# A change to a kernel

A Trainium2 kernel in raw Bass. Each change is traced through the code before it is run; then its result is given, and at the end why.

## The inputs

From the reference program:

~~~python
D_MODEL = 1024
BATCH = 1
SEQ = 256
DEPTH = 1
RET_HEADS = 8
RET_HEAD_DIM = 64
RET_WIDTH = RET_HEADS * RET_HEAD_DIM
RET_CHUNK = 128
MLA_HEADS = 8
MLA_NOPE_DIM = 64
MLA_ROPE_DIM = 32
MLA_V_DIM = 64
MLA_Q_RANK = 256
MLA_KV_RANK = 128
MLA_WIDTH = MLA_HEADS * MLA_V_DIM
MIX_WIDTH = RET_WIDTH + MLA_WIDTH
IN_WIDTH = 4 * RET_WIDTH + MLA_Q_RANK + MLA_KV_RANK + MLA_ROPE_DIM
D_FF = 2816
CONV_WIDTH = 3
Q_BLOCK = 128
ROPE_BASE = 10000.0
EPS = 1e-6
ATTN_GROUPS = ((128, 1), (512, 4), (2048, 16))
ATTN_HEADS_PER_GROUP = 8
ATTN_HEAD_DIM = 64
ATTN_BLOCK = 128
N_ATTN_HEADS = len(ATTN_GROUPS) * ATTN_HEADS_PER_GROUP
ATTN_QKV_WIDTH = 3 * N_ATTN_HEADS * ATTN_HEAD_DIM
ATTN_OUT = ATTN_HEADS_PER_GROUP * ATTN_HEAD_DIM
GLA_HEADS = 4
GLA_DK = D_MODEL // 2
GLA_DV = D_MODEL
GLA_HK = GLA_DK // GLA_HEADS
GLA_HV = GLA_DV // GLA_HEADS
GLA_GATE_RANK = 16
GLA_TAU = 16.0
GLA_CHUNK = 64
D_FF_2 = 4 * D_MODEL
N_BRANCHES = 2
D_IN = sum(_IN_SIZES)
def setup_inputs(seed=0):
    out = dict(first_inputs(seed))
    for name, value in second_inputs(seed + 1).items():
        if name != "x":
            out[name + "_2"] = value
    return out
def setup_inputs(seed=0):
    import zlib
    import numpy as np
    out = dict(_drawn_inputs(seed))
    spreads = {}
    factors = {'ret_gn_w': 5.306,
     'mla_q_norm_w': 8.0,
     'mla_kv_norm_w': 8.0,
     'ffn_norm_w': 3.346,
     'conv_b': 6.606,
     'norm1_g_2': 3.893,
     'attn_q_norm_g_2': 8.0,
     'attn_k_norm_g_2': 8.0,
     'gla_gate_bias_2': 4.11,
     'gla_out_norm_g_2': 8.0,
     'branch_gate_bias_2': 4.026,
     'norm2_g_2': 3.252}
    for name, (base, spread) in spreads.items():
        noise = np.random.default_rng([zlib.crc32(name.encode()), seed]).standard_normal(out[name].shape)
        drawn = base * np.exp(spread * noise) if base else spread * noise
        out[name] = __import__('jax').numpy.asarray(drawn.astype(out[name].dtype))
    for name, factor in factors.items():
        out[name] = (out[name] * factor).astype(out[name].dtype)
    return out
~~~

## The kernel

This version passes the check below. Parts that the changes do not touch are left out, as marked.

~~~python
from collections import namedtuple
from contextlib import ExitStack
import numpy as np
import concourse.bass as bass
from concourse import mybir
P = 128
F32 = mybir.dt.float32
F32R = mybir.dt.float32r
I32 = mybir.dt.int32
ALU = mybir.AluOpType
ACT = mybir.ActivationFunctionType
AX = mybir.AxisListType
TOKENS, D = 256, 1024
TT = TOKENS // P
KT = D // P
EPS = 1e-6
RAW, RING = 3, 4
HALF = 1024
RH, RD = 8, 64
RW = RH * RD
MH, NOPE, PE_D, MV = 8, 64, 32, 64
QK = NOPE + PE_D
QR, KVR = 256, 128
FF1 = 2816
CH1 = FF1 // 256
AH, AG, AD = 8, 3, 64
DIL = (1, 4, 16)
GH, GK, GV = 4, 128, 256
# ... lines 29 to 31 left out
AW = AG * AH * AD
# ... lines 33 to 37 left out
FAR = 1e30
LEVELS = 7
VEC = {}
# ... lines 41 to 57 left out
def constants():
# ... lines 59 to 72 left out
    for a in range(TT):
        keys = (a + 1) * P
        d = a * P + i[:, None] - np.arange(keys)[None, :]
        for g, dil in enumerate(DIL):
# ... lines 77 to 87 left out
M_ATT = M_IN2 + 9
M_R = M_ATT + 6 * AG
M_GATE = M_R + 4
M_BR = M_GATE + 8
M_OUT2 = M_BR + 6
# ... lines 93 to 99 stand in the diff
TWO_PI = (6.28125, 0.0019350051879882812, 3.0199159819e-07)
MAGIC = 1.5 * 2 ** 23
ROOT_GUESS = 0x5F3759DF
def slab_table(w):
    def rows(x, k0, k1, c0, c1):
        return x[k0 * P:k1 * P, c0:c1].rearrange("(k p) c -> p k c", p=P)
    def chunk(x, c0, c1):
        return [(rows(x, k, k + 4, c0, c1), 2 * (c1 - c0), 0) for k in (0, 4)]
    w_in, w_in_2 = w.w_in[0], w.w_in_2[0]
    one = chunk(w_in, 2048, 2464) + chunk(w_in, 0, 512) + chunk(w_in, 512, 1024)
    one += [(rows(w.w_uq[0], 0, 2, 0, 768), 768, 0), (rows(w.w_ukv[0], 0, 1, 0, 1024), 512, 0)]
# ... lines 111 to 114 left out
    two = chunk(w_in_2, GQ0, GQ0 + 512) + chunk(w_in_2, GK0, GK0 + 512)
    two += [(rows(w_in_2, 0, KT, GA0, GA0 + 16), 64, 0)]
    two += chunk(w_in_2, GV0, GV0 + 512) + chunk(w_in_2, GV0 + 512, GV0 + 1024)
    for g in range(AG):
        for part in range(3):
            two += chunk(w_in_2, part * AW + g * 512, part * AW + g * 512 + 512)
    for c in (GR0, GR0 + 512):
# ... lines 122 to 130 stand in the diff
    return {**dict(enumerate(one)), **{M_IN2 + n: t for n, t in enumerate(two)}}
def ffn_columns(m):
    if m < M_IN2:
        return 0 if m == M_IN2 - 1 or m >= M_FF1 + 2 and (m - M_FF1 - 2) % 3 == 2 else 256
    return 0 if m == M_END - 1 or (m > M_FF2 and (m - M_FF2) % 2 == 0) else 256
SEMAPHORES = (
    "x_in first_x0 first_x1 first_x2 first_x3 first_w0 first_w1 first_w2 act_warm ident_in pos_in consts_in vecs_in fw_in gate_up_in levels_in dil_in out_stored "
    "hi_done lo_done mm_done acc_free0 acc_free1 "
    "act_chain dve_chain pool_chain "
    "ssq inverse_rms x_scaled x_turned h_hi_done h_lo_done x_added x_tiles tile_done "
    "trig_arg trig latent_scaled latents_turned latents_hi latents_lo "
    "mla_q_ready mla_k_ready mla_q_turned mla_k_turned mla_qT mla_kT mla_scores mla_masked mla_exp "
    "mla_turned mla_pt mla_pv mla_o "
    "ret_roped ret_q_turned ret_k_turned ret_qT ret_kT ret_scores ret_masked ret_o_head ret_copied "
# ... lines 145 to 155 stand in the diff
def two_blocks_kernel(nc, w, consts, out):
    with ExitStack() as ctx:
        def sb(name, shape, dt=F32):
            return ctx.enter_context(nc.sbuf_tensor(name, shape, dt))
        bank = ctx.enter_context(nc.psum_tensor("bank", [P, 8, 512], F32))
        raw = sb("raw", [P, RAW, 2 * HALF])
        w_hi = sb("w_hi", [P, RING, HALF], F32R)
        w_lo = sb("w_lo", [P, RING, HALF], F32R)
        h_hi = sb("h_hi", [P, KT, TOKENS], F32R)
        h_lo = sb("h_lo", [P, KT, TOKENS], F32R)
        a_hi = sb("a_hi", [P, 12, TOKENS], F32R)
        a_lo = sb("a_lo", [P, 12, TOKENS], F32R)
# ... lines 168 to 172 left out
        st = sb("stats", [P, 96])
        arena = sb("arena", [P, 26016])
        s = Semaphores(*[ctx.enter_context(nc.semaphore(n)) for n in SEMAPHORES])
        raw_in = [ctx.enter_context(nc.semaphore(f"raw_in{r}")) for r in range(RAW)]
        acc_free = (s.acc_free0, s.acc_free1)
        first_x = (s.first_x0, s.first_x1, s.first_x2, s.first_x3)
        first_w = (s.first_w0, s.first_w1, s.first_w2)
# ... lines 180 to 185 stand in the diff
                n *= d
            v = arena[:, at:at + n]
            if len(dims) == 2:
                return v.rearrange("p (a b) -> p a b", b=dims[1])
            if len(dims) == 3:
                return v.rearrange("p (a b c) -> p a b c", b=dims[1], c=dims[2])
            if len(dims) == 4:
                return v.rearrange("p (a b c d) -> p a b c d", b=dims[1], c=dims[2], d=dims[3])
            return v
        def column(name, k=0):
            r = VEC[name][0] + k
            return vec[:, r:r + 1]
        def flat(v):
            return v.rearrange("p a b -> p (a b)")
# ... lines 200 to 204 left out
        def pair(c, width=512):
            return bank[:, 2 * (c % 2):2 * (c % 2) + 2, 0:width]
# ... lines 207 to 222 left out
        r_row = area(2048, TOKENS)
# ... lines 224 to 239 left out
        run = area(7168, GH * TOKENS)
        z = area(8192, GH * TOKENS)
        g_in = area(9216, GH, TT, P)
        resets = area(9216, GH * TOKENS)
        g_cross = area(10240, GH, P)
        levels = area(10752, LEVELS + 1, P)
        paT = area(11776, TOKENS)
        gate_up = area(12032, GH * GK)
        a_tok = area(12576, 2, TT, 512)
        aqT = area(14624, 4 * AG, TOKENS)
        akT = area(17696, 4 * AG, TOKENS)
        av = area(20768, TT, AW)
        asq = area(23840, TT, 512)
# ... lines 253 to 263 stand in the diff
        def turn(dst, src, rows=P):
            return nc.tensor.transpose(dst, src, ident[0:rows, 0:rows])
        block = ctx.enter_context(nc.Block())
        @block.sync
        def _(sp):
            def load_slab(slot, m, dst, src):
                if not isinstance(m, int) or m >= RAW:
                    sp.wait_ge(s.lo_done, m * 2 - 2 * RAW + 2)
                sp.dma_start(dst, src).then_inc(raw_in[slot], 16)
            def load(m):
                src = table[m][0]
                _, k, c = src.shape
                load_slab(m % RAW, m, raw[:, m % RAW, 0:k * c].rearrange("p (k c) -> p k c", c=c), src)
# ... lines 277 to 311 left out
            sp.wait_ge(s.mm_done, 2 * M_FF1)
            sp.dma_start(fw, w.final_norm_w.rearrange("(o d) -> o d", o=1).to_broadcast([P, D])).then_inc(s.fw_in, 16)
# ... lines 314 to 318 left out
            sp.dma_start(dil, consts[:, C_DIL:C_LEVEL]).then_inc(s.dil_in, 16)
# ... lines 320 to 335 left out
        def _(gp):
            steps = 0
            def link(ins):
                nonlocal steps
                steps += 1
                ins.then_inc(s.pool_chain, 1)
                gp.wait_ge(s.pool_chain, steps)
# ... lines 343 to 354 left out
        def _(pe):
            def passes(dst, l_hi, l_lo, r_hi, r_lo, start, stop):
                nc.tensor.matmul(dst, l_hi, r_hi, start=start, stop=False)
                nc.tensor.matmul(dst, l_hi, r_lo, start=False, stop=False)
                return nc.tensor.matmul(dst, l_lo, r_hi, start=False, stop=stop)
            LAST = "last"
            def half_rows(n, width, k0, kn, lhs, accs, first, last, ready=None, i=None):
                q = n % RING
                pe.wait_ge(s.lo_done, n + 1 if i is None else i * 12 + n + 1)
# ... lines 364 to 397 left out
            def half_columns(n, kn, c, dst, lhs, i=None, ready=None):
                q = n % RING
                pe.wait_ge(s.lo_done, n + 1 if i is None else i * 12 + n + 1)
                for t in range(c):
                    for k in range(kn):
                        if ready:
                            ready(k)
                        at = (k * c + t) * P
                        wh, wl = w_hi[:, q, at:at + P], w_lo[:, q, at:at + P]
                        ins = passes(dst[:, t * TOKENS:(t + 1) * TOKENS], wh, wl, lhs[0][:, k, :], lhs[1][:, k, :],
                                     k == 0, k == kn - 1)
                ins.then_inc(s.mm_done, 1)
            def turn_x(src, added, banks=(4, 5, 6, 7)):
                for a in range(TT):
                    added(a)
                    for k in range(KT):
                        ins = turn(bank[:, banks[k // 2], k % 2 * TOKENS + a * P:k % 2 * TOKENS + (a + 1) * P],
                                   src[:, a, k * P:(k + 1) * P])
                        if a == 1 and k % 2 == 1:
                            ins.then_inc(s.x_turned, 1)
            def turn_tiles(count, src, done, banks=(4, 5, 6, 7), free=None):
                for k in range(count):
                    b = banks[k // 2]
                    if k % 2 == 0 and free:
                        free(k // 2)
                    for a in range(TT):
                        at = k % 2 * TOKENS + a * P
                        ins = turn(bank[:, b, at:at + P], src(a, k))
                    if k % 2 == 1 or k == count - 1:
                        ins.then_inc(done, 1)
# ... lines 428 to 552 left out
            turn_x(xn, lambda a: pe.wait_ge(s.x_scaled, a + 1))
# ... lines 554 to 567 left out
            pe.wait_ge(s.acc_free0, 6)
            ff1_up(n1, 0, None, 0, ready)
            pe.wait_ge(s.acc_free1, 5)
# ... lines 571 to 583 left out
            turn_x(x, lambda a: pe.wait_ge(s.x_tiles, 2 + a), IN2_BANKS)
# ... lines 585 to 587 left out
            pe.wait_ge(s.acc_free1, 6)
            pe.wait_ge(s.inverse_rms, 2)
            for f in range(2):
                q = (n2 + 8 + f) % RING
                pe.wait_ge(s.lo_done, n2 + 9 + f)
# ... lines 593 to 595 left out
                ins.then_inc(s.mm_done, 1)
# ... lines 597 to 601 left out
            pe.wait_ge(s.acc_free1, 7)
# ... lines 603 to 609 left out
            pe.wait_ge(s.acc_free0, 7)
# ... lines 611 to 626 left out
            def level(t):
                q_, k_ = (gqT, gkT) if t == 8 else (qe, ke)
                pe.wait_ge(s.gla_qe, min(t + 1, 8))
                if t == 0:
                    pe.wait_ge(s.row_taken, 1)
                else:
                    pe.wait_ge(s.gla_taken, t)
# ... lines 634 to 642 left out
                ins.then_inc(s.gla_level, 1)
            for t in range(3 * AG + 2):
                chunk_rows(n2 + 18 + 4 * t, C_ATT + t, 512, h, halves=(0, 1))
                if 2 <= t < 3 * AG + 2 and (t - 2) % 3 < 2:
# ... lines 647 to 650 left out
            pe.wait_ge(s.gla_taken, 9)
            pe.wait_ge(s.att_T, 2 * AG)
            for a in range(TT):
                for hd in range(GH):
                    o = bank[:, 4 + 2 * a + hd // 2, hd % 2 * GV:(hd % 2 + 1) * GV]
                    v = [gv[:, t, hd * GV:(hd + 1) * GV] for t in range(TT)]
                    if a == 1:
# ... lines 658 to 748 stand in the diff
                    pe.wait_ge(s.up_relu, j0 - 2 if i is None else i * 3 + j0 - 2)
                for f in range(2):
                    half_columns(n + f, KT, 1, bank[:, b, f * TOKENS:(f + 1) * TOKENS], h, i, ready if f == 0 else None)
            n3 = 2 * M_FF2
# ... lines 753 to 764 left out
        def _(act):
            chain = [0]
            def link(ins):
                chain[0] += 1
                ins.then_inc(s.act_chain, 1)
                act.wait_ge(s.act_chain, chain[0])
            def split_hi(n, size, cols, i=None):
# ... lines 772 to 777 left out
                if i is not None or n >= RING:
                    act.wait_ge(s.mm_done, n - RING + 1 if i is None else i * 12 + n - RING + 1)
# ... lines 780 to 782 left out
                nc.scalar.copy(dst, raw_half(m % RAW, half, size, cols)).then_inc(s.hi_done, 1)
            def hi(*ns, i=None):
                for n in ns:
                    _, size, cols = table[n // 2] if n // 2 in table else (None, HALF, ffn_columns(n // 2))
                    split_hi(n, size, cols, i)
            def evacuate(dst, src, c, mm, func=ACT.Copy, rms=None):
                act.wait_ge(s.mm_done, mm)
# ... lines 790 to 794 left out
                ins.then_inc(acc_free[c % 2], 1)
            def mean_squares():
                for a in range(TT):
                    ins = nc.scalar.activation(xn[:, a, :], x[:, a, :], ACT.Square, scale=D ** -0.5,
                                               accum_out=st[:, a:a + 1])
                ins.then_inc(s.ssq, 1)
            def turned_hi(dst, at, count, turned, before, gain, done, banks=(4, 5, 6, 7)):
                for k in range(count):
                    if k % 2 == 0:
                        act.wait_ge(turned, before + k // 2 + 1)
                    ins = nc.scalar.activation(dst[:, at + k, :], bank[:, banks[k // 2], k % 2 * 256:k % 2 * 256 + 256],
                                               ACT.Copy, scale=gain(k))
                    if k % 2 == 1 or k == count - 1:
                        ins.then_inc(done, 1)
# ... lines 809 to 824 left out
            act.wait_ge(s.acc_free0, 1)
            for a in range(TT):
                nc.scalar.activation(xn[:, a, 0:QR], proj[:, a, 2048:2304], ACT.Square, scale=QR ** -0.5,
                                     accum_out=st[:, 4 + a:5 + a])
            for a in range(TT):
                ins = nc.scalar.activation(xn[:, a, QR:QR + KVR], proj[:, a, 2304:2432], ACT.Square,
                                           scale=KVR ** -0.5, accum_out=st[:, 6 + a:7 + a])
# ... lines 832 to 850 left out
            for b in range(2):
                act.wait_ge(s.ret_q_turned, b + 1)
                nc.scalar.copy(flat(rqT[:, 2 * b:2 * b + 2, :]), bank[:, 4 + b, :]).then_inc(s.ret_qT, 1)
            hi(22, 23)
            evacuate(proj[:, :, 1024:1536], pair(7), 7, 20, rms=2)
            for r in range(4):
                act.wait_ge(s.mla_q_turned, r + 1)
                nc.scalar.activation(flat(mqT[0:QK, 2 * r:2 * r + 2, :]), bank[0:QK, 4 + r, :], ACT.Copy,
                                     scale=-QK ** -0.5).then_inc(s.mla_qT, 1)
# ... lines 860 to 864 left out
            for hd in range(MH + 1):
                if hd == 2:
                    act.wait_ge(s.ret_centred, 1)
                    nc.scalar.activation(xn[:, :, 0:512], proj[:, :, 0:512], ACT.Square,
                                         scale=RD ** -0.5).then_inc(s.ret_sq, 1)
                if hd == 6:
                    turned_hi(a_hi, 0, 4, s.mixed_turned, 0, lambda k: column("ret_gn_w", k), s.mixed_hi, (2, 3))
                if hd < MH:
                    act.wait_ge(s.mla_masked, hd + 1)
                    for a in range(TT):
                        row = sT[:, hd % 2, 0:P] if a == 0 else sT[:, hd % 2, P:3 * P]
                        at = 2 * hd + a
                        ins = nc.scalar.activation(row, row, ACT.Exp, scale=-1.0, bias=st[:, 16 + at:17 + at],
                                                   accum_out=st[:, 32 + at:33 + at])
# ... lines 879 to 891 left out
            for half in range(2):
                for a in range(TT):
                    if half == 1:
                        act.wait_ge((s.x_tiles, s.acc_free0)[a], (1, 6)[a])
                    cols = slice(half * 512, half * 512 + 512)
                    at = a + 10 * half
                    ins = nc.scalar.activation(xn[:, a, cols], x[:, a, cols], ACT.Square, scale=D ** -0.5,
                                               accum_out=st[:, at:at + 1])
# ... lines 900 to 902 left out
            def taps(j, e, v):
                for f in range(2):
                    t = 22 * v + f
                    bias, scale = VEC["conv_b"][0] + t, CW2 + t
                    ins = nc.scalar.activation(
                        conv[:, v, e, f * 256:f * 256 + 256], bank[:, 2 * e + v, f * 256:f * 256 + 256], ACT.Identity,
                        bias=vec[:, bass.ds(j * 2 + bias, 1)] if not isinstance(j, int) else
                        vec[:, 2 * j + bias:2 * j + bias + 1],
                        scale=vec[:, bass.ds(j * 2 + scale, 1)] if not isinstance(j, int) else
                        vec[:, 2 * j + scale:2 * j + scale + 1])
                ins.then_inc(s.taps, 1)
            def ff1_chunk(j, e, mm, split1, split2, split3):
                act.wait_ge(s.mm_done, mm)
                taps(j, e, 0)
                split1()
                act.wait_ge(s.mm_done, mm + 2)
# ... lines 919 to 923 left out
                nc.scalar.copy(flat(a_hi[:, 2 * e:2 * e + 2, :]), act1[:, e, :]).then_inc(s.act_hi_done, 1)
# ... lines 925 to 950 left out
            nc.scalar.activation(gqT.rearrange("p (b h) t -> p b (h t)", b=2), bank[:, 4:6, :], ACT.Copy,
                                 scale=GK ** -0.5).then_inc(s.gla_qT, 1)
            for hd in range(GH):
                ins = nc.scalar.activation(z[:, hd * TOKENS:(hd + 1) * TOKENS],
                                           bank[:, 6 + hd // 2, hd % 2 * TOKENS:(hd % 2 + 1) * TOKENS], ACT.Identity,
                                           bias=column("gla_gate_bias_2", hd))
# ... lines 957 to 963 left out
            nc.scalar.activation(soft, soft, ACT.Ln, bias=1.0).then_inc(s.gla_soft, 1)
            hi(n2 + 19, n2 + 20, n2 + 21)
            evacuate(gv[:, :, 512:1024], pair(C_GLA + 4), C_GLA + 4, n2 + 18, rms=8)
            def level_decay(t):
                act.wait_ge(s.gla_diff, t + 1)
                nc.scalar.activation(z, z, ACT.Exp, scale=1.0 / 16).then_inc(s.gla_e, 1)
            def heads_out(t):
# ... lines 971 to 973 left out
                nc.scalar.activation(dst.rearrange("p (b k) t -> p b (k t)", b=2), bank[:, 6:8, :], ACT.Copy,
                                     scale=column(("attn_q_norm_g_2", "attn_k_norm_g_2")[t % 3])).then_inc(s.att_T, 1)
            for t in range(3 * AG + 2):
# ... lines 977 to 981 left out
                g, part = t // 3, t % 3
# ... lines 983 to 985 left out
                else:
                    dst = av[:, :, g * 512:g * 512 + 512] if part == 2 else a_tok[:, part]
                    evacuate(dst, pair(C_ATT + t), C_ATT + t, n + 4, rms=8)
                    if part < 2:
                        nth = 2 * g + part
                        c = C_ATT + t
                        act.wait_ge(acc_free[c % 2], c // 2 + 1)
                        if nth >= 1:
                            act.wait_ge(s.att_ms, nth)
                        nc.scalar.activation(asq, a_tok[:, part], ACT.Square, scale=AD ** -0.5).then_inc(
                            s.att_squared, 1)
                if t <= LEVELS:
                    level_decay(t)
# ... lines 999 to 1053 stand in the diff
            hi(*range(n + 16, n + 24))
            turned_hi(h_hi, 0, KT, s.x_turned, 8, lambda k: column("norm2_g_2", k), s.h_hi_done)
            mean_squares()
            def ff2_chunk(j, e, mm, split1, split2):
                act.wait_ge(s.mm_done, mm)
# ... lines 1059 to 1061 left out
                nc.scalar.copy(flat(a_hi[:, 2 * e:2 * e + 2, :]), square2[:, e, :]).then_inc(s.up_hi, 1)
# ... lines 1063 to 1075 left out
        def _(dve):
            chain = [0]
            def link(ins):
                chain[0] += 1
                ins.then_inc(s.dve_chain, 1)
                dve.wait_ge(s.dve_chain, chain[0])
            def lo(*ns, i=None):
                for n in ns:
                    _, size, cols = table[n // 2] if n // 2 in table else (None, HALF, ffn_columns(n // 2))
                    dve.wait_ge(s.hi_done, n + 1 if i is None else i * 12 + n + 1)
                    dst, h = w_lo[:, n % RING, 0:size], w_hi[:, n % RING, 0:size].bitcast(F32)
                    if cols:
                        dst = dst.rearrange("p (k c) -> p k c", c=cols // 2)
                        h = h.rearrange("p (k c) -> p k c", c=cols // 2)
                    nc.vector.tensor_tensor(dst, raw_half(n // 2 % RAW, n % 2, size, cols), h, ALU.subtract).then_inc(
                        s.lo_done, 1)
# ... lines 1092 to 1095 left out
            def inverse_root(v, src=None, done=None, count=None):
# ... lines 1097 to 1105 left out
                if done is not None:
                    ins.then_inc(done, 1)
                    dve.wait_ge(done, count)
# ... lines 1109 to 1111 left out
            def turned_lo(dst, dst_hi, at, count, hi_done, before, gain, done, banks=(4, 5, 6, 7)):
                for k in range(count):
                    if k % 2 == 0:
                        dve.wait_ge(hi_done, before + k // 2 + 1)
                    ins = nc.vector.scalar_tensor_tensor(
                        dst[:, at + k, :], bank[:, banks[k // 2], k % 2 * 256:k % 2 * 256 + 256], gain(k),
                        dst_hi[:, at + k, :].bitcast(F32), ALU.mult, ALU.subtract)
                    if k % 2 == 1 or k == count - 1:
                        ins.then_inc(done, 1)
# ... lines 1121 to 1268 left out
            for hd in range(MH):
# ... lines 1270 to 1274 left out
                for a in range(TT):
                    at, cols = 16 + 2 * hd + a, slice(0, P) if a == 0 else slice(P, 3 * P)
# ... lines 1277 to 1327 left out
            def ff1_chunk(j, e, split1, split2, split3):
# ... lines 1329 to 1336 left out
                nc.vector.tensor_tensor(flat(a_lo[:, 2 * e:2 * e + 2, :]), act1[:, e, :],
                                        flat(a_hi[:, 2 * e:2 * e + 2, :]).bitcast(F32), ALU.subtract).then_inc(
# ... lines 1339 to 1351 left out
            def add_down(nth, mm, done, inverse_ms=None):
                for a in range(TT):
                    dve.wait_ge((s.tile_done, s.mm_done)[a], (nth, mm)[a])
# ... lines 1355 to 1359 left out
                    ins.then_inc(done, 1)
# ... lines 1361 to 1391 left out
            nc.vector.tensor_copy(r_row, bank[:, 4, 0:TOKENS]).then_inc(s.row_taken, 1)
# ... lines 1393 to 1410 left out
            for t in range(3 * AG + 2):
                n = n2 + 18 + 4 * t
                lo(n + 4, n + 5)
                if 1 <= t <= LEVELS + 1:
                    dve.wait_ge(s.gla_e, t)
                    nc.vector.tensor_tensor(flat(qe), flat(gqT), z, ALU.mult)
                    nc.vector.tensor_tensor(flat(ke), flat(gkT), z, ALU.mult).then_inc(s.gla_qe, 1)
                if 1 <= t <= 3 * AG and (t - 1) % 3 < 2:
                    over_rms(t - 1)
                if t <= LEVELS:
                    if t >= 1:
                        dve.wait_ge(s.gla_qe, t)
# ... lines 1423 to 1425 left out
                if heads:
# ... lines 1427 to 1431 left out
                    nc.vector.tensor_reduce(v, asq.rearrange("p a (h c) -> p a h c", c=AD), AX.X,
                                            ALU.add).then_inc(s.att_ms, 1)
# ... lines 1434 to 1436 left out
                if 1 <= t <= 9:
                    dve.wait_ge(s.gla_level, t)
                if t == 1:
                    nc.vector.tensor_copy(flat(g_cross), bank[:, 4, :]).then_inc(s.gla_taken, 1)
                elif 2 <= t <= 9:
                    lv = LEVELS if t == 9 else LEVELS - t + 1
                    mask = levels[:, lv:lv + 1, :].bitcast(I32).to_broadcast([P, 8, P])
# ... lines 1444 to 1519 stand in the diff
            lo(n + 14, n + 15)
            mixed(3, n + 12)
            lo(*range(n + 16, n + 20))
            add_chunk(C_OUT2, C_OUT2, 2 * M_OUT2 + 4)
            lo(n + 20, n + 21)
            add_tile(C_OUT2 + 1, C_OUT2, 0, 3, s.x_tiles)
            add_tile(C_OUT2 + 1, C_OUT2, 1, 2 * M_OUT2 + 8, s.acc_free0)
            turned_lo(h_lo, h_hi, 0, KT, s.h_hi_done, 11, lambda k: column("norm2_g_2", k), s.h_lo_done)
            lo(n + 22, n + 23)
            dve.wait_ge(s.ssq, 6)
            link(nc.vector.tensor_scalar(st[:, 2:4], st[:, 0:2], EPS, None, ALU.add))
            nc.vector.reciprocal(st[:, 2:4], st[:, 2:4])
            def ff2_chunk(j, e, split1, split2):
# ... lines 1533 to 1537 left out
                nc.vector.tensor_tensor(flat(a_lo[:, 2 * e:2 * e + 2, :]), square2[:, e, :],
                                        flat(a_hi[:, 2 * e:2 * e + 2, :]).bitcast(F32), ALU.subtract).then_inc(
# ... lines 1540 to 1575 left out
~~~

## The check

Each version is built for the chip and then run in the instruction-level simulator with its race detector on. The run must end, and the outputs must be finite and agree with the reference within bounds. A version can fail by a data race, a semaphore race, a deadlock, NaN or inf, wrong values, a read of memory that it has not written, or a refusal by the build. The simulator fills memory that was never written with NaN and refuses most reads of bytes that still belong to an earlier tile.

## Change 1, to the kernel above

~~~diff
--- before.py
+++ after.py
@@ -93,7 +93,7 @@
 M_FF2 = M_OUT2 + 4
 M_END = M_FF2 + 2 * CH2
 C_OUT, C_GLA, C_ATT, C_R = 9, 11, 16, 25
-C_GATE, C_BR, C_OUT2 = 27, 31, 35
+C_OUT2 = 29
 PARTS = ("x", "x_turned", "positions", "w_in", "w_uq", "w_ukv", "w_out", "w_up", "w_down", "final_norm_w", "w_in_2",
          "gla_gate_up_2", "w_attn_branch_2", "w_gla_branch_2", "w_out_2", "w_ff_up_2", "w_ff_down_2", "vectors")
 Parts = namedtuple("Parts", PARTS)
@@ -122,9 +122,9 @@
         two += chunk(w_in_2, c, c + 512)
     for c in range(GG0, GG0 + 2048, 256):
         two += [(rows(w_in_2, 0, KT, c, c + 256), HALF, 256)]
-    for c in (0, 512):
-        two += [(rows(w.w_attn_branch_2[0], 0, 4, c, c + 512), HALF, 512)]
-        two += [(rows(w.w_gla_branch_2[0], 0, KT, q, q + 256), HALF, 256) for q in (c, c + 256)]
+    attn = [(rows(w.w_attn_branch_2[0], 0, 4, c, c + 512), HALF, 512) for c in (0, 512)]
+    gla = [(rows(w.w_gla_branch_2[0], 0, KT, c, c + 256), HALF, 256) for c in (0, 256, 512, 768)]
+    two += gla[0:2] + attn + gla[2:4]
     for c in (0, 512):
         two += chunk(w.w_out_2[0], c, c + 512)
     assert len(two) == M_FF2 - M_IN2
@@ -145,11 +145,11 @@
     "ret_centred ret_sq ret_y mixed_turned mixed_hi mixed_lo "
     "taps tap1 gate_conv val_conv gate_silu act_ready act_hi_done act_lo_done "
     "gla_turned gla_qT gla_kT pa_done row_done row_taken gla_logits gla_z  gla_soft gla_diff "
-    "gla_e gla_qe gla_level gla_taken gla_o gla_go gla_ssq gla_ready gate_done "
+    "gla_e gla_qe gla_level gla_taken gla_o gla_go gla_ssq gla_ready gate_free gate_done "
     "go_turned go_hi go_lo "
     "att_squared att_ms root_guessed root_found att_scaled att_turned att_T "
-    "att_scores att_masked att_exp att_turnedp att_pt att_pv att_o oa_turned oa_hi oa_lo "
-    "mix_ready mix_hi mix_lo "
+    "att_scores att_masked att_exp att_normed att_turnedp att_pt att_pv oa_hi oa_lo "
+    "mix_taken mix_ready mix_hi mix_lo "
     "up_relu up_square up_hi up_lo"
 ).split()
 Semaphores = namedtuple("Semaphores", SEMAPHORES)
@@ -180,6 +180,7 @@
         table = slab_table(w)
         IN2_BANKS = (0, 1, 4, 5)
         UQ_BANKS, UKV_BANKS = (2, 4), (6, 0)
+        MIX_BANKS = ((6, 4), (7, 5), (2, 3), (0, 1))
         def area(at, *dims):
             n = 1
             for d in dims:
@@ -253,11 +254,10 @@
         dil = area(24864, 9 * P)
         go = area(5120, TT, GH * GV)
         silu_r = area(0, TT, GH * GV)
-        go_squares = area(3072, TT, GH * GV)
+        go_squares = area(23840, GH * GV)
         gates = (area(3072, KT, TOKENS), area(7168, KT, TOKENS))
         p = area(9216, 2, 6 * P)
         ppT = area(10752, 2, 6 * P)
-        oa = area(23840, TT, 512)
         mix = area(12576, 2, 2, 512)
         relu2 = area(3072, 3, 512)
         square2 = area(4608, 3, 512)
@@ -658,91 +658,105 @@
                         nc.tensor.matmul(o, g_cross[:, hd, :], v[0], start=True, stop=False)
                     ins = nc.tensor.matmul(o, g_in[:, hd, a, :], v[a], start=a == 0, stop=True)
                 ins.then_inc(s.gla_o, 1)
-            def fill(f):
-                c = C_GATE + f // 4
-                if f % 4 == 0:
-                    pe.wait_ge(acc_free[c % 2], c // 2)
-                t = f % 4
-                half_columns(2 * M_GATE + f, KT, 1, bank[:, 2 * (c % 2) + t // 2, t % 2 * TOKENS:(t % 2 + 1) * TOKENS], h)
-            def att_score(u):
-                a, i = u // AH, u % AH
+            filled = [0]
+            def fill(parts):
+                for _ in range(parts):
+                    f, part = filled[0] // 4, filled[0] % 4
+                    filled[0] += 1
+                    n, j = 2 * M_GATE + f, f // 2
+                    if part == 0:
+                        pe.wait_ge(s.lo_done, n + 1)
+                        if f == 0:
+                            pe.wait_ge(s.acc_free1, 13)
+                        elif f % 2 == 0 and j >= 2:
+                            pe.wait_ge(s.gate_free, j - 1)
+                    acc = bank[:, 2 + j % 2, f % 2 * TOKENS:(f % 2 + 1) * TOKENS]
+                    for k in (2 * part, 2 * part + 1):
+                        wh, wl = w_hi[:, n % RING, k * P:(k + 1) * P], w_lo[:, n % RING, k * P:(k + 1) * P]
+                        ins = passes(acc, wh, wl, h_hi[:, k, :], h_lo[:, k, :], k == 0, k == KT - 1)
+                    if part == 3:
+                        ins.then_inc(s.mm_done, 1)
+            def att_score(v):
+                a, k0 = v // 4, v % 4
                 keys = (a + 1) * P
-                r = i % 2 * AD
-                if u >= 1:
-                    pe.wait_ge(s.att_masked, u)
+                if v == 0:
+                    pe.wait_ge(s.acc_free0, 14)
+                    pe.wait_ge(s.gla_go, 2)
+                else:
+                    pe.wait_ge(s.att_masked, 2 * v)
                 for g in range(AG):
-                    k = g * 4 + i // 2
-                    at = (4 + u % 2) * 512 + g * keys if a == 0 else 4 * 512 + g * keys
-                    ins = nc.tensor.matmul(bank[:, at // 512, at % 512:at % 512 + keys],
-                                           aqT[r:r + AD, k, a * P:(a + 1) * P], akT[r:r + AD, k, 0:keys],
-                                           start=True, stop=True)
+                    k, at = g * 4 + k0, g * keys
+                    for e in range(2):
+                        r = e * AD
+                        ins = nc.tensor.matmul(bank[:, 4 * e + at // 512, at % 512:at % 512 + keys],
+                                               aqT[r:r + AD, k, a * P:(a + 1) * P], akT[r:r + AD, k, 0:keys],
+                                               start=True, stop=True)
                 ins.then_inc(s.att_scores, 1)
             def att_turn(u, part):
-                done = u if u < AH else AH + 2 * (u - AH)
+                done = (u if u < AH else AH + 2 * (u - AH)) + part
                 if part == 0:
-                    pe.wait_ge(s.att_exp, u + 1)
-                if done + part >= 1:
-                    pe.wait_ge(s.att_pt, done + part)
+                    pe.wait_ge(s.att_normed, u + 1)
+                if done >= 1:
+                    pe.wait_ge(s.att_pt, done)
                 for b in range(3):
                     at = (3 * part + b) * P
                     ins = turn(bank[:, 6, b * P:(b + 1) * P], p[:, u % 2, at:at + P])
                 ins.then_inc(s.att_turnedp, 1)
-            def att_value(u):
-                a, i = u // AH, u % AH
+            def att_value(v):
+                a, k0 = v // 4, v % 4
+                u = 2 * v + 1
                 pe.wait_ge(s.att_pt, u + 1 if a == 0 else AH + 2 * (u - AH) + 2)
-                if u == AH:
-                    pe.wait_ge(s.att_o, 1)
-                o = bank[:, 7, i * AD:(i + 1) * AD]
+                if v == 4:
+                    pe.wait_ge(s.oa_lo, 1)
                 n = AG * (a + 1)
                 for b in range(n):
                     g, t = b // (a + 1), b % (a + 1)
-                    ins = nc.tensor.matmul(o, ppT[:, u % 2, b * P:(b + 1) * P],
-                                           av[:, t, g * 512 + i * AD:g * 512 + (i + 1) * AD], start=b == 0, stop=b == n - 1)
+                    for e in range(2):
+                        c = g * 512 + (2 * k0 + e) * AD
+                        ins = nc.tensor.matmul(bank[e * AD:(e + 1) * AD, 7, k0 * P:(k0 + 1) * P], av[:, t, c:c + AD],
+                                               ppT[:, e, b * P:(b + 1) * P], start=b == 0, stop=b == n - 1)
                 ins.then_inc(s.att_pv, 1)
-            fill(0)
-            pe.wait_ge(s.gla_go, 2)
+            fill(4)
             att_score(0)
-            fill(1)
-            for u in range(2 * AH):
-                if 0 < u < 2 * AH - 1:
-                    fill(u + 1)
-                att_turn(u, 0)
-                if u + 1 < 2 * AH:
-                    att_score(u + 1)
-                if u > 0:
-                    att_value(u - 1)
-                if u >= AH:
-                    att_turn(u, 1)
-            att_value(2 * AH - 1)
-            pe.wait_ge(s.gla_ready, 1)
-            pe.wait_ge(s.att_masked, 2 * AH)
-            turn_tiles(4, lambda a, k: go[:, a, k * P:(k + 1) * P], s.go_turned, (4, 5))
-            pe.wait_ge(s.att_o, 2)
-            turn_tiles(4, lambda a, k: oa[:, a, k * P:(k + 1) * P], s.oa_turned, (6, 7))
-            turn_tiles(4, lambda a, k: go[:, a, 512 + k * P:640 + k * P], s.go_turned, (4, 5),
-                       lambda b: pe.wait_ge(s.go_lo, b + 1))
+            fill(4)
+            for v in range(AH):
+                parts = v // 4 + 1
+                for u in (2 * v, 2 * v + 1):
+                    for part in range(parts):
+                        att_turn(u, part)
+                        if u % 2 == 0 or part < parts - 1:
+                            fill(3 - parts)
+                if v + 1 < AH:
+                    att_score(v + 1)
+                else:
+                    pe.wait_ge(s.gla_ready, 1)
+                    pe.wait_ge(s.att_masked, 2 * AH)
+                    turn_tiles(4, lambda a, k: go[:, a, k * P:(k + 1) * P], s.go_turned, (4, 5))
+                fill(2 if parts == 2 else 3)
+                if v + 1 == AH:
+                    turn_tiles(4, lambda a, k: go[:, a, 512 + k * P:640 + k * P], s.go_turned, (0, 1))
+                att_value(v)
+                fill(2)
             b0 = 2 * M_BR
-            for e in range(2):
-                if e == 0:
-                    pe.wait_ge(s.oa_lo, 2)
-                for t in range(2):
-                    c = C_BR + 2 * e + t
-                    pe.wait_ge(acc_free[c % 2], c // 2)
-                    half_columns(b0 + 6 * e + t, 4, 2, bank[:, 2 * (c % 2), :], (a_hi, a_lo))
-                if e == 0:
-                    pe.wait_ge(s.go_lo, 4)
-                for t in range(2):
-                    c = C_BR + 2 * e + t
-                    for f in range(2):
-                        half_columns(b0 + 6 * e + 2 + 2 * t + f, KT, 1,
-                                     bank[:, 2 * (c % 2) + 1, f * TOKENS:(f + 1) * TOKENS],
-                                     (a_hi[:, 4:12, :], a_lo[:, 4:12, :]))
+            oa_both, go_both = (a_hi, a_lo), (a_hi[:, 4:12, :], a_lo[:, 4:12, :])
+            def gla_branch(n, q):
+                for f in range(2):
+                    half_columns(n + f, KT, 1, bank[:, MIX_BANKS[q][1], f * TOKENS:(f + 1) * TOKENS], go_both)
+            pe.wait_ge(s.go_lo, 4)
+            gla_branch(b0, 0)
+            gla_branch(b0 + 2, 1)
+            pe.wait_ge(s.oa_lo, 2)
+            pe.wait_ge(s.gate_free, 8)
+            for q in range(4):
+                half_columns(b0 + 4 + q, 4, 2, bank[:, MIX_BANKS[q][0], :], oa_both)
+            gla_branch(b0 + 8, 2)
+            gla_branch(b0 + 10, 3)
             for c in range(2):
                 mixed_ready = lambda k: pe.wait_ge(s.mix_lo, k // 2 + 1) if k % 2 == 0 else None
                 chunk_rows(2 * M_OUT2 + 4 * c, C_OUT2 + c, 512, h, mixed_ready, (0, 1, 2, 3) if c == 0 else (0, 1))
                 if c == 1:
                     chunk_rows(2 * M_OUT2 + 4 * c, C_OUT2 + c, 512, h, None, LAST)
-            turn_x(x, lambda a: pe.wait_ge(s.x_tiles, 4) if a == 0 else pe.wait_ge(s.acc_free0, 19))
+            turn_x(x, lambda a: pe.wait_ge(s.x_tiles, 4) if a == 0 else pe.wait_ge(s.acc_free0, 16))
             ready = h_ready(3)
             def ff2_up(n, b, j0, i=None, ready=None):
                 if i is not None or j0 >= 3:
@@ -999,55 +1013,70 @@
             for a in range(TT):
                 act.wait_ge(s.gla_o, a + 1)
                 nc.scalar.copy(go[:, a, :], flat(bank[:, 4 + 2 * a:6 + 2 * a, :])).then_inc(s.gla_go, 1)
-            hi(2 * M_GATE + 4)
             def square_heads(a):
                 if a == 0:
+                    act.wait_ge(s.att_masked, 1)
                     act.wait_ge(s.gla_go, 2)
                 for hd in range(GH):
                     at = 16 + GH * a + hd
-                    ins = nc.scalar.activation(go_squares[:, a, hd * GV:(hd + 1) * GV], go[:, a, hd * GV:(hd + 1) * GV],
+                    ins = nc.scalar.activation(go_squares[:, hd * GV:(hd + 1) * GV], go[:, a, hd * GV:(hd + 1) * GV],
                                                ACT.Square, scale=GV ** -0.5, accum_out=st[:, at:at + 1])
                 if a == 1:
                     ins.then_inc(s.gla_ssq, 1)
-            def gate(c):
-                act.wait_ge(acc_free[c % 2], c // 2 + 1)
-                for k in range(4 * (c - C_GATE), 4 * (c - C_GATE) + 4):
-                    g = gates[k // KT][:, k % KT, :]
-                    ins = nc.scalar.activation(g, g, ACT.Sigmoid, bias=column("branch_gate_bias_2", k))
+            def gate(g):
+                act.wait_ge(s.gate_free, 2 * g + 2)
+                for k in range(4 * g, 4 * g + 4):
+                    out_ = gates[k // KT][:, k % KT, :]
+                    ins = nc.scalar.activation(out_, out_, ACT.Sigmoid, bias=column("branch_gate_bias_2", k))
                 ins.then_inc(s.gate_done, 1)
             def weights_back(u, part):
                 done = (u if u < AH else AH + 2 * (u - AH)) + part
                 act.wait_ge(s.att_turnedp, done + 1)
                 if u >= 2:
-                    act.wait_ge(s.att_pv, u - 1)
+                    act.wait_ge(s.att_pv, u // 2)
                 nc.scalar.copy(ppT[:, u % 2, 3 * P * part:3 * P * (part + 1)], bank[:, 6, 0:3 * P]).then_inc(s.att_pt, 1)
-            for u in range(2 * AH):
-                keys = AG * (u // AH + 1) * P
-                act.wait_ge(s.att_masked, u + 1)
-                nc.scalar.activation(p[:, u % 2, 0:keys], p[:, u % 2, 0:keys], ACT.Exp, scale=-1.0,
-                                     bias=st[:, 32 + u:33 + u],
-                                     accum_out=st[:, 80 + u:81 + u]).then_inc(s.att_exp, 1)
-                weights_back(u, 0)
-                if u > 0:
-                    hi(2 * M_GATE + 4 + u)
-                if u < TT:
-                    square_heads(u)
-                if u >= AH:
-                    weights_back(u, 1)
+            def out_hi(a):
+                act.wait_ge(s.att_pv, 4 * a + 4)
+                nc.scalar.copy(a_hi[:, 0:4, a * P:(a + 1) * P],
+                               bank[:, 7, :].rearrange("p (k t) -> p k t", k=4)).then_inc(s.oa_hi, 1)
+            n = 2 * M_GATE + 4
+            for v in range(AH):
+                for u in (2 * v, 2 * v + 1):
+                    keys = AG * (v // 4 + 1) * P
+                    act.wait_ge(s.att_masked, u + 1)
+                    nc.scalar.activation(p[:, u % 2, 0:keys], p[:, u % 2, 0:keys], ACT.Exp, scale=-1.0,
+                                         bias=st[:, 32 + u:33 + u], accum_out=st[:, 80 + u:81 + u]).then_inc(s.att_exp, 1)
+                if v < TT:
+                    square_heads(v)
+                if v >= 1:
+                    hi(n + 2 * v - 1)
+                if v == 4:
+                    out_hi(0)
+                for u in (2 * v, 2 * v + 1):
+                    for part in range(v // 4 + 1):
+                        weights_back(u, part)
+                if v + 1 < AH:
+                    hi(n + 2 * v)
             turned_hi(a_hi, 4, 4, s.go_turned, 0, lambda k: column("gla_out_norm_g_2", k % 2), s.go_hi)
-            turned_hi(a_hi, 0, 4, s.oa_turned, 0, lambda k: 1.0, s.oa_hi, (6, 7))
-            turned_hi(a_hi, 8, 4, s.go_turned, 2, lambda k: column("gla_out_norm_g_2", k % 2), s.go_hi)
+            turned_hi(a_hi, 8, 4, s.go_turned, 2, lambda k: column("gla_out_norm_g_2", k % 2), s.go_hi, (0, 1))
+            hi(n + 14, n + 15)
+            out_hi(1)
             n = 2 * M_BR
             def mixed_hi(q):
                 act.wait_ge(s.mix_ready, q + 1)
                 nc.scalar.copy(flat(h_hi[:, 2 * q:2 * q + 2, :]), mix[:, 0, q % 2, :]).then_inc(s.mix_hi, 1)
-            for c in range(C_GATE, C_GATE + 4):
-                gate(c)
-            hi(n + 4, n + 5, n + 6, n + 7)
+            gate(0)
+            hi(n + 4)
+            gate(1)
+            hi(n + 5)
+            gate(2)
+            hi(n + 6)
+            gate(3)
+            hi(n + 7, n + 8, n + 9)
             mixed_hi(0)
-            hi(n + 8, n + 9)
+            hi(n + 10)
             mixed_hi(1)
-            hi(n + 10, n + 11, n + 12, n + 13)
+            hi(n + 11, n + 12, n + 13)
             mixed_hi(2)
             hi(n + 14, n + 15)
             mixed_hi(3)
@@ -1444,76 +1473,85 @@
                     nc.vector.copy_predicated(g_in.rearrange("p h a t -> p (h a) t"), mask,
                                               bank[:, 4:6, :].rearrange("p b (n t) -> p (b n) t", t=P)).then_inc(
                                                   s.gla_taken, 1)
-            def att_out(a):
-                dve.wait_ge(s.att_pv, AH * (a + 1))
-                sums = st[:, 80 + AH * a:88 + AH * a]
-                link(nc.vector.reciprocal(sums, sums))
-                nc.vector.tensor_tensor(oa[:, a, :].rearrange("p (h c) -> p h c", c=AD),
-                                        bank[:, 7, :].rearrange("p (h c) -> p h c", c=AD),
-                                        sums.rearrange("p (h o) -> p h o", o=1).to_broadcast([P, AH, AD]),
-                                        ALU.mult).then_inc(s.att_o, 1)
-            def gate_half(f):
-                lo(2 * M_GATE + 4 + f)
-                if f % 4 == 3:
-                    g = f // 4
-                    c = C_GATE + g
-                    dve.wait_ge(s.mm_done, 2 * M_GATE + f + 1)
-                    nc.vector.tensor_tensor(gates[g // 2][:, g % 2 * 4:g % 2 * 4 + 4, :],
-                                            pair(c).rearrange("p b (k t) -> p (b k) t", k=2),
-                                            r_row.rearrange("p (o t) -> p o t", o=1).to_broadcast([P, 4, TOKENS]),
-                                            ALU.mult).then_inc(acc_free[c % 2], 1)
+            def att_norm(u):
+                dve.wait_ge(s.att_exp, u + 1)
+                total, keys = st[:, 80 + u:81 + u], AG * (u // AH + 1) * P
+                link(nc.vector.reciprocal(total, total))
+                nc.vector.tensor_scalar(p[:, u % 2, 0:keys], p[:, u % 2, 0:keys], total, None, ALU.mult).then_inc(
+                    s.att_normed, 1)
+            def out_lo(a):
+                dve.wait_ge(s.oa_hi, a + 1)
+                nc.vector.tensor_tensor(a_lo[:, 0:4, a * P:(a + 1) * P], bank[:, 7, :].rearrange("p (k t) -> p k t", k=4),
+                                        a_hi[:, 0:4, a * P:(a + 1) * P].bitcast(F32), ALU.subtract).then_inc(s.oa_lo, 1)
+            def gate_scaled(j):
+                dve.wait_ge(s.mm_done, 2 * M_GATE + 2 * j + 2)
+                nc.vector.tensor_tensor(gates[j // 4][:, j % 4 * 2:j % 4 * 2 + 2, :],
+                                        bank[:, 2 + j % 2, :].rearrange("p (k t) -> p k t", k=2),
+                                        r_row.rearrange("p (o t) -> p o t", o=1).to_broadcast([P, 2, TOKENS]),
+                                        ALU.mult).then_inc(s.gate_free, 1)
             dve.wait_ge(s.dil_in, 16)
-            for u in range(2 * AH):
-                a = u // AH
+            n = 2 * M_GATE + 4
+            for v in range(AH):
+                a = v // 4
                 keys = AG * (a + 1) * P
-                dve.wait_ge(s.att_scores, u + 1)
-                if u >= 2:
-                    dve.wait_ge(s.att_turnedp, u - 1 if u - 2 < AH else AH + 2 * (u - 2 - AH) + 2)
-                src = bank[:, 4 + u % 2, 0:keys] if a == 0 else flat(bank[:, 4:6, :])[:, 0:keys]
-                nc.vector.tensor_tensor_reduce(p[:, u % 2, 0:keys], src, dil[:, 3 * P * a:3 * P * a + keys], 1.0, FAR,
-                                               ALU.add, ALU.min, st[:, 32 + u:33 + u]).then_inc(s.att_masked, 1)
-                if u > 0:
-                    gate_half(u - 1)
-                if u == 2:
+                dve.wait_ge(s.att_scores, v + 1)
+                if v >= 1:
+                    dve.wait_ge(s.att_turnedp, 2 * v if v <= 4 else AH + 4 * (v - 4))
+                for e in range(2):
+                    u = 2 * v + e
+                    nc.vector.tensor_tensor_reduce(p[:, e, 0:keys], flat(bank[:, 4 * e:4 * e + 2, :])[:, 0:keys],
+                                                   dil[:, 3 * P * a:3 * P * a + keys], 1.0, FAR, ALU.add, ALU.min,
+                                                   st[:, 32 + u:33 + u]).then_inc(s.att_masked, 1)
+                att_norm(2 * v)
+                if v >= 1:
+                    lo(n + 2 * v - 1)
+                att_norm(2 * v + 1)
+                if v >= 5:
+                    gate_scaled(v - 1)
+                if v == 4:
+                    out_lo(0)
+                if v == 2:
                     dve.wait_ge(s.gla_ssq, 1)
                     root_guess(st[:, 16:24], st[:, 16:24], heads_newton[:, 0, 0:8], heads_newton[:, 1, 0:8]).then_inc(
                         s.root_guessed, 1)
-                if u == 9:
+                if v == 3:
                     dve.wait_ge(s.root_found, 2 * AG + 2)
                     for c in (C_R, C_R + 1):
                         dve.wait_ge(acc_free[c % 2], c // 2 + 1)
-                if 9 <= u < 13:
-                    for at in (2 * u - 18, 2 * u - 17):
-                        a, cols = at // GH, slice(at % GH * GV, at % GH * GV + GV)
-                        ins = nc.vector.scalar_tensor_tensor(go[:, a, cols], go[:, a, cols], st[:, 16 + at:17 + at],
-                                                             silu_r[:, a, cols], ALU.mult, ALU.mult)
-                    if u == 12:
+                if 3 <= v < 7:
+                    for at in (2 * v - 6, 2 * v - 5):
+                        r, cols = at // GH, slice(at % GH * GV, at % GH * GV + GV)
+                        ins = nc.vector.scalar_tensor_tensor(go[:, r, cols], go[:, r, cols], st[:, 16 + at:17 + at],
+                                                             silu_r[:, r, cols], ALU.mult, ALU.mult)
+                    if v == 6:
                         ins.then_inc(s.gla_ready, 1)
-                if u == AH + 1:
-                    att_out(0)
-            gate_half(2 * AH - 1)
-            att_out(1)
+                if v + 1 < AH:
+                    lo(n + 2 * v)
+                if v < 4:
+                    gate_scaled(v)
             turned_lo(a_lo, a_hi, 4, 4, s.go_hi, 0, lambda k: column("gla_out_norm_g_2", k % 2), s.go_lo)
-            turned_lo(a_lo, a_hi, 0, 4, s.oa_hi, 0, lambda k: 1.0, s.oa_lo, (6, 7))
-            turned_lo(a_lo, a_hi, 8, 4, s.go_hi, 2, lambda k: column("gla_out_norm_g_2", k % 2), s.go_lo)
+            turned_lo(a_lo, a_hi, 8, 4, s.go_hi, 2, lambda k: column("gla_out_norm_g_2", k % 2), s.go_lo, (0, 1))
+            gate_scaled(7)
+            lo(n + 14, n + 15)
+            out_lo(1)
             n = 2 * M_BR
             def mixed(q, mm):
-                c = C_BR + q
                 dve.wait_ge(s.mm_done, mm)
                 for br in range(2):
                     ins = nc.vector.tensor_tensor(mix[:, br, q % 2, :], flat(gates[br][:, 2 * q:2 * q + 2, :]),
-                                                  bank[:, 2 * (c % 2) + br, :], ALU.mult)
-                ins.then_inc(acc_free[c % 2], 1)
-                dve.wait_ge(acc_free[c % 2], c // 2 + 1)
+                                                  bank[:, MIX_BANKS[q][br], :], ALU.mult)
+                taken = (s.mix_taken, s.mix_taken, s.acc_free1, s.acc_free0)[q]
+                ins.then_inc(taken, 1)
+                dve.wait_ge(taken, (1, 2, 14, 15)[q])
                 nc.vector.tensor_tensor(mix[:, 0, q % 2, :], mix[:, 0, q % 2, :], mix[:, 1, q % 2, :],
                                         ALU.add).then_inc(s.mix_ready, 1)
                 dve.wait_ge(s.mix_hi, q + 1)
                 nc.vector.tensor_tensor(flat(h_lo[:, 2 * q:2 * q + 2, :]), mix[:, 0, q % 2, :],
                                         flat(h_hi[:, 2 * q:2 * q + 2, :]).bitcast(F32), ALU.subtract).then_inc(s.mix_lo, 1)
-            lo(n + 4, n + 5, n + 6, n + 7)
+            lo(*range(n + 4, n + 9))
             dve.wait_ge(s.gate_done, 4)
-            mixed(0, n + 4)
-            lo(n + 8, n + 9)
+            mixed(0, n + 5)
+            lo(n + 9)
             mixed(1, n + 6)
             lo(n + 10, n + 11, n + 12, n + 13)
             mixed(2, n + 10)
~~~

### Trace

**Step 1, the diff in order.**
- Constants: `C_OUT2` goes from 35 to 29; `C_GATE` and `C_BR` go.
- Slab table: the branch slabs become gla0, gla1, attn0, attn1, gla2, gla3.
- Semaphores: `gate_free`, `att_normed`, `mix_taken` come; `att_o`, `oa_turned` go.
- `MIX_BANKS` is new; `go_squares` shrinks to 1024 floats at 23840; `oa` goes.
- PE: gate work is cut into quarter halves on banks 2/3; head pairs score into banks 0/1 and 4/5; values land transposed in bank 7; the second go turn uses banks 0/1; the branch order changes; the `acc_free0` wait goes from 19 to 16.
- ACT: squares, gates, `out_hi` and the split order are new.
- DVE: `att_norm`, `out_lo`, `gate_scaled` are new; `mixed` is recounted.

**Step 2, fill count.** Are all 16 gate halves finished? Two `fill(4)` give 8 parts. For v<4: `fill(2)` after the even turn, then 3, then 2, so 7. For v≥4: one after each of three turns, then 2 and 2, again 7. 8+56=64=16·4, so each half raises `mm_done` once, in slab order.

**Step 3, weight splits.** With n=2·M_GATE+4, ACT runs `hi(n)` at v=0, `hi(n+2v-1)` and `hi(n+2v)` up to v=6, `hi(n+13)` at v=7, then n+14 and n+15. DVE mirrors it. Since M_BR = M_GATE+8, n+12..n+15 are branch halves b0..b0+3, and the later `n + 4` continues without a gap. The t loop's last trip prints `lo(n + 4, n + 5)`, which are gate halves 0 and 1; halves 2 and 3 lie in left-out lines, as the removed `hi(2*M_GATE + 4)` presumes.

**Step 4, can those splits deadlock?** `hi(n+2v-1)` needs half f=2v-1 finished, 8v parts; PE enters trip v with 7v+8. At v=7 that is 57 against 56. `hi(n+2v)` needs 8v+4 parts: v=5 has 43 of 44, and the fill after `att_turn(10, 0)` supplies the last; v=6 has 50 of 52, supplied by the fills after both turns of u=12. ACT reaches that `hi` only after `weights_back` of u=13, later still. PE's first new half at v=1 is part 16, half 4, whose `lo(n)` is in DVE trip 0. In v=7, parts up to 63 need half 15=n+11, split in trip 6. No cycle.

**Step 5, gate banks.** Half f with even f and j≥2 waits `gate_free >= j-1`, that is `gate_scaled(j-2)`, the last reader of that bank. j=5 starts at part 40 in trip 4, needing `gate_scaled(3)` at the end of DVE trip 3. j=6 is part 48, after `att_value(5)`, needing `gate_scaled(4)` in DVE trip 5. j=7 is part 56 in trip 6, needing `gate_scaled(5)` in DVE trip 6. Each precedes anything that PE could owe. The two halves of a bank run one after another, so the second start does not break an open group. First use is closed by `acc_free1` 13, chunk 25's release (25//2+1).

**Step 6, scores.** Head e uses rows 64e and bank 4e or 4e+1. The Trainium skill's PSUM page warns that different row tiles must not write one bank at once; here they have separate banks. For a=1, offsets 0, 256, 512 with 256 keys stay inside a bank. Banks 0/1 wait for `acc_free0` 14 (chunk 26), banks 4/5 for `gla_go` 2; later trips wait for both masks through `2 * v`. DVE overwrites p after `att_turnedp` 8 at v=4 and 12 at v=5, which are all turns of u=7 and u=9.

**Step 7, values.** Stationary `av[:, t, c:c + AD]` gives 64 output rows, at partitions 0 or 64, and the moving block is 128 wide. The e groups interleave with starts in one bank; does one clear the other's bits? They hold different quadrants, and the PSUM page confines a start's clearing to the quadrants written. Groups for successive k0 are closed before the next starts. Feature order is k0·128+e·64, matching head 2·k0+e in `aqT`, so `out_hi` lands in the right `a_hi` tile. Block b maps to group b//(a+1), as p is laid out.

**Step 8, normalisation and handoffs.** `att_norm` waits for the exponent, links the reciprocal, then scales; `att_turn` waits `att_normed`. ppT slots are reused after `att_pv >= u//2`: u=2 waits 1, u=15 waits 7, both already earlier on PE. Bank 7: `out_hi(0)` waits `att_pv` 4, `out_lo(0)` waits that, `att_value(4)` waits `oa_lo` 1. ACT reaches `out_hi(0)` before the turns of u=8 are copied, but `att_value(3)` depends on none of those.

**Step 9, scratch overlap.** `go_squares` now lies on `asq` (23840..24864), clear of `av` and `dil`. `att_masked` 1 puts it behind DVE's reads of `asq`, since the VectorE queue is FIFO. Square rows a=0 and a=1 share bytes; `hi(n)` between them is waited for by `lo(n)`, which precedes mask 3 that ACT awaits. `gates[0]` (3072..5120) is written from trip 0, after `att_scores` 1, past the gla matmuls. Owners of that area in left-out lines are unseen.

**Step 10, go turns.** Both turns follow `att_masked` 16, so banks 0, 1, 4, 5 are drained. The second posts `go_turned` 3 and 4, read by ACT with `before` 2 from banks (0, 1). `gla_ready` comes at DVE v=6, an earlier trip.

**Step 11, branches.** gla q=0,1 take banks 4 and 5 after `go_lo` 4; attn takes 6, 7, 2, 0 after `oa_lo` 2 and `gate_free` 8; gla q=2,3 take 3 and 1. `mixed(0, n+5)` covers b0+4, `mixed(1, n+6)` b0+5, `mixed(2, n+10)` b0+9, and q=3 n+12. ACT's `hi(n+9)` needs b0+5, already split by `lo(*range(n + 4, n + 9))`; `hi(n+13)` needs b0+9, whose lo precedes `mixed(1)`. Attn halves are 256 columns, gla slabs 256, so q agrees on both. `gate(g)` waits `2 * g + 2`, exactly its two scaled pieces.

**Step 12, accumulators.** `acc_free1` is 13, then 14 by `mixed(2)`; `acc_free0` is 14, then 15 by `mixed(3)`. Chunks 29 and 30 sit on banks 2/3 and 0/1, just those released, with c//2 = 14 and 15. `add_tile` brings `acc_free0` to 16, as `turn_x` awaits. Waits inside `chunk_rows` and the tail of ff2 are left out; an absolute `acc_free` count there would matter, but none is printed.

**Step 13, weighing.** No fault is found in the printed lines. The riskiest new access is the transposed value write to two partition halves of bank 7, closed by the quadrant rule, `oa_lo` 1 before `att_value(4)` and `oa_lo` 2 before the attn branches. The next is the split order against the slower fill, closed by the counts of step 4. The forecast is a pass, with residual doubt in unseen waits.

Verdict before the run: it passes the check (chance of passing: 82 in 100).

### Result

The version passed the check.

## Why change 1 passed

A near version failed with a data race:

~~~text
RaceCondition: Single-core race (core 0)
WRITE(w_hi) without proper synchronization with prior op READ(w_hi) which is DVE instruction #613, but this WRITE is only synchronized with DVE instructions through #612.
Prior Instruction I-6929 : DVE TensorTensor wait:S[hi_done]>=165 out=[dt.float32r@w_lo_set:[[4096, 128], [1, 1024]]] in=[dt.float32@raw_set+2048:[[6144, 128], [256, 8], [1, 128]], dt.float32@w_hi_set:[[4096, 128], [1, 1024]]] op=AluOpType.subtract  update:S[lo_done]++1
Current Instruction I-5485 : ACT TensorCopy wait:S[mm_done]>=161 out=[dt.float32r@w_hi_set:[[4096, 128], [1, 1024]]] in=[dt.float32@raw_set+2048:[[6144, 128], [256, 8], [1, 128]]]  update:S[hi_done]++1
~~~

From that version to this one:

~~~diff
--- before.py
+++ after.py
@@ -94,5 +94,5 @@
 M_END = M_FF2 + 2 * CH2
 C_OUT, C_GLA, C_ATT, C_R = 9, 11, 16, 25
-C_BR, C_OUT2 = 25, 29
+C_OUT2 = 29
 PARTS = ("x", "x_turned", "positions", "w_in", "w_uq", "w_ukv", "w_out", "w_up", "w_down", "final_norm_w", "w_in_2",
          "gla_gate_up_2", "w_attn_branch_2", "w_gla_branch_2", "w_out_2", "w_ff_up_2", "w_ff_down_2", "vectors")
@@ -1014,5 +1014,4 @@
                 act.wait_ge(s.gla_o, a + 1)
                 nc.scalar.copy(go[:, a, :], flat(bank[:, 4 + 2 * a:6 + 2 * a, :])).then_inc(s.gla_go, 1)
-            hi(2 * M_GATE + 4)
             def square_heads(a):
                 if a == 0:
~~~

The easiest break is the weight ring: each half must be split by ACT exactly once. For the ring slot, the printed lines of `split_hi` wait only for PE, `mm_done >= n - RING + 1`, and not directly for DVE's earlier read of the same half. A single split needs no such wait: PE waits `lo_done` before using a half, so `mm_done` implies that DVE has read it.

In the new loop `hi(n + 2 * v)` at v=0 already splits `n = 2 * M_GATE + 4`. The near version kept the old `hi(2 * M_GATE + 4)` before `square_heads` as well. The message fits: `hi_done>=165` is the `lo` of half 164, and `mm_done>=161` is the `hi` of half 164 (164 − 4 + 1). Both read `raw_set+2048` in the gate slab's 256-column form; 164 is 2 · 80 + 4, which takes `M_GATE` as 80; its base `M_IN2` stands in left-out lines. The first copy lets DVE start its subtraction; the second copy writes `w_hi` again with nothing ordering it after DVE #613. ACT being ordered only through #612 is likely the chain through `att_normed` and `att_turnedp`.

Deleting the old line leaves one split and one `hi_done` count per half. In the kernel before the change the same line was safe: its loop began at `hi(2 * M_GATE + 4 + u)` only for `u > 0`. The deciding rule comes from the code, and the message confirms it.

On a chip. No chip run of this version is shown, and a pass in the simulator leaves that open.

The trace in hindsight. The forecast was right. Step 3 decided it: it lists `hi(n)` at v=0, then each later half once, with DVE mirroring, and notes the removed `hi(2*M_GATE + 4)`. It did not spell out that keeping that line would copy half 164 twice. The counts in steps 2, 4, 5, 11 and 12 recompute as given: 64 parts, 57 against 56, 43 of 44, 50 of 52. Step 3 (the splits of gate halves 2 and 3), step 9 (owners of the scratch area) and step 12 (waits in `chunk_rows` and the ff2 tail) rested on left-out lines; the pass settles those doubts for the simulator.

To carry over. When a loop's first trip takes over a prefetch that used to stand before the loop, list the index of every split and check that each ring half is written once, because the writer's wait here covers only the previous user of the slot.
